# A change to a kernel

A Trainium2 kernel in raw Bass. Each change is traced through the code before it is run; then its result is given, and at the end why.

## The inputs

From the reference program:

~~~python
D_MODEL = 1024
BATCH = 1
SEQ = 1024
DEPTH = 2
ROPE_THETA = 10000.0
NORM_EPS = 1e-6
Q_BLOCK = 128
DIFF_HEADS = 4
DIFF_HEAD_DIM = 64
DIFF_QK_WIDTH = DIFF_HEADS * 2 * DIFF_HEAD_DIM
DIFF_WIDTH = DIFF_HEADS * 2 * DIFF_HEAD_DIM
DIFF_SUBLN_EPS = 1e-5
MLA_HEADS = 4
MLA_NOPE_DIM = 64
MLA_ROPE_DIM = 32
MLA_V_DIM = 64
MLA_Q_RANK = 256
MLA_KV_RANK = 128
MLA_WIDTH = MLA_HEADS * MLA_V_DIM
RET_HEADS = 4
RET_QK_DIM = 64
RET_V_DIM = 64
RET_CHUNK = 128
RET_QK_WIDTH = RET_HEADS * RET_QK_DIM
RET_WIDTH = RET_HEADS * RET_V_DIM
RET_GN_EPS = 1e-6
MIX_WIDTH = DIFF_WIDTH + MLA_WIDTH + RET_WIDTH
IN_SIZES = (DIFF_QK_WIDTH, DIFF_QK_WIDTH, DIFF_WIDTH,
            MLA_Q_RANK, MLA_KV_RANK, MLA_ROPE_DIM,
            RET_QK_WIDTH, RET_QK_WIDTH, RET_WIDTH, RET_WIDTH)
IN_COLS = sum(IN_SIZES)
FFN_HIDDEN = -(-8 * D_MODEL // (3 * 256)) * 256
kernel_name = "hybrid_diff_mla_retention_block"
_drawn_inputs = setup_inputs
def setup_inputs(seed: int = 0) -> dict:
    key = jax.random.key(seed)
    ks = jax.random.split(key, 24)
    f32 = jnp.float32
    L = DEPTH
    def dense(k, shape, fan_in):
        return jax.random.normal(k, shape, f32) * (fan_in ** -0.5)
    def gain(k, shape):
        return 1.0 + 0.01 * jax.random.normal(k, shape, f32)
    x = jax.random.normal(ks[0], (BATCH, SEQ, D_MODEL), f32)
    positions = (jnp.arange(SEQ, dtype=jnp.int32)[None, :]
                 + jax.random.randint(ks[1], (BATCH, 1), 0, 1024, dtype=jnp.int32))
    return {
        "x": x,
        "positions": positions,
        "attn_norm": gain(ks[2], (L, D_MODEL)),
        "w_in": dense(ks[3], (L, D_MODEL, IN_COLS), D_MODEL),
        "diff_lam_q1": 0.1 * jax.random.normal(ks[4], (L, DIFF_HEAD_DIM), f32),
        "diff_lam_k1": 0.1 * jax.random.normal(ks[5], (L, DIFF_HEAD_DIM), f32),
        "diff_lam_q2": 0.1 * jax.random.normal(ks[6], (L, DIFF_HEAD_DIM), f32),
        "diff_lam_k2": 0.1 * jax.random.normal(ks[7], (L, DIFF_HEAD_DIM), f32),
        "diff_subln": gain(ks[8], (L, 2 * DIFF_HEAD_DIM)),
        "mla_q_norm": gain(ks[9], (L, MLA_Q_RANK)),
        "mla_w_uq": dense(ks[10], (L, MLA_Q_RANK, MLA_HEADS * (MLA_NOPE_DIM + MLA_ROPE_DIM)), MLA_Q_RANK),
        "mla_kv_norm": gain(ks[11], (L, MLA_KV_RANK)),
        "mla_w_ukv": dense(ks[12], (L, MLA_KV_RANK, MLA_HEADS * (MLA_NOPE_DIM + MLA_V_DIM)), MLA_KV_RANK),
        "ret_gn_w": gain(ks[13], (L, RET_WIDTH)),
        "ret_gn_b": 0.01 * jax.random.normal(ks[14], (L, RET_WIDTH), f32),
        "w_out": dense(ks[15], (L, MIX_WIDTH, D_MODEL), MIX_WIDTH),
        "ffn_norm": gain(ks[16], (L, D_MODEL)),
        "w_gate": dense(ks[17], (L, D_MODEL, FFN_HIDDEN), D_MODEL),
        "w_up": dense(ks[18], (L, D_MODEL, FFN_HIDDEN), D_MODEL),
        "w_down": dense(ks[19], (L, FFN_HIDDEN, D_MODEL), FFN_HIDDEN),
        "final_norm": gain(ks[20], (D_MODEL,)),
    }
def setup_inputs(seed=0):
    import zlib
    import numpy as np
    out = dict(_drawn_inputs(seed))
    spreads = {}
    factors = {'attn_norm': 3.706,
     'diff_subln': 7.842,
     'mla_q_norm': 8.0,
     'mla_kv_norm': 8.0,
     'ret_gn_w': 8.0,
     'ret_gn_b': 8.0,
     'ffn_norm': 6.233,
     'final_norm': 5.914}
    for name, (base, spread) in spreads.items():
        noise = np.random.default_rng([zlib.crc32(name.encode()), seed]).standard_normal(out[name].shape)
        drawn = base * np.exp(spread * noise) if base else spread * noise
        out[name] = jnp.asarray(drawn.astype(out[name].dtype))
    for name, factor in factors.items():
        out[name] = (out[name] * factor).astype(out[name].dtype)
    return out
~~~

## The kernel

This version passes the check below. Parts that the changes do not touch are left out, as marked.

~~~python
import math
from contextlib import ExitStack
import numpy as np
import concourse.bass as bass
from concourse import mybir
F32 = mybir.dt.float32
F32R = mybir.dt.float32r
I32 = mybir.dt.int32
ALU = mybir.AluOpType
ACT = mybir.ActivationFunctionType
AX_X = mybir.AxisListType.X
P = 128
DEPTH = 2
SEQ = 1024
D = 1024
T = SEQ // P
KD = D // P
DESC = range(T - 1, -1, -1)
DIFF_HEADS, DIFF_DIM = 4, 64
# ... lines 20 to 26 left out
PAIRS = HALF // P
KH = KD // 2
# ... lines 29 to 36 left out
NORM_EPS, SUBLN_EPS, GN_EPS = 1e-6, 1e-5, 1e-6
# ... lines 38 to 43 left out
ATT_UNITS = DIFF_HEADS * T + MLA_HEADS * T
# ... lines 45 to 47 left out
NORM2_RINGS = 2 * KD + 2
RING = 2 * KD + 4 * (T + PT_RINGS) + (T + 4 * (2 * T + PT_RINGS)) + 2 * T + 2 * KD + NORM2_RINGS
# ... lines 50 to 56 stand in the diff
    return u // 4 + 1
DIFF_STEPS = range(-T, DIFF_HEADS * T + 2)
def diff_rings():
    ring, after = 2 * KD, {}
# ... lines 61 to 67 stand in the diff
def mla_back_rings():
    ring, back = 2 * KD + DIFF_HEADS * (T + PT_RINGS) + 2 * T, {}
    for a in range(MLA_HEADS * T + 3):
# ... lines 71 to 75 left out
        if a + T < MLA_HEADS * T:
# ... lines 77 to 83 stand in the diff
    s_done=2 * DIFF_HEADS * T + MLA_HEADS * T, s_max=2 * DIFF_HEADS * T + MLA_HEADS * T,
    s_exp=2 * DIFF_HEADS * T + MLA_HEADS * T,
    inv_sum=ATT_UNITS, lam_ratio=DIFF_HEADS * T, p_ready=DIFF_HEADS * T, pv_done=ATT_UNITS, o_free=ATT_UNITS,
    o_sq=DIFF_HEADS * T, o_ms=3 * DIFF_HEADS * T, o_rr=DIFF_HEADS * T, o_out=ATT_UNITS,
# ... lines 88 to 103 left out
SUM_CREDIT, STEP_CREDIT, X_CREDIT = 1, 1, T
# ... lines 105 to 109 left out
DN_STEPS = 7 * PAIRS
# ... lines 111 to 139 left out
def hybrid_block_kernel(nc, x, positions, attn_norm, w_in, diff_lam_q1, diff_lam_k1, diff_lam_q2, diff_lam_k2,
# ... lines 141 to 147 left out
    x_dram = nc.dram_tensor("x_scratch", (SEQ, D), F32, kind="Internal").ap()
    base = 16512
    KB = 1024
    HT, WSLOT, XREG, EREG, MREG, CREG = 0, 64 * KB, 128 * KB, 160 * KB, 176 * KB, 200 * KB
# ... lines 152 to 169 left out
    X = sb("X", [P, T, D], F32, XREG)
# ... lines 171 to 224 left out
    rows, rows1 = sb("rows", [P, 4, D], F32, MREG), sb("rows1", [P, 4, D], F32, EREG)
    row_square = sb("row_square", [P, D], F32, MREG + 16 * KB)
# ... lines 227 to 296 left out
    attn_gain = small(KD)
# ... lines 298 to 303 left out
    row_ss = small(T)
    row_ms = small(T)
    row_rstd = small(T)
# ... lines 307 to 329 left out
    with ctx:
        ctx.enter_context(nc.allow_non_contiguous_dma(reason="columns of gains and positions, a few KB"))
        banks = ctx.enter_context(nc.psum_tensor("banks", [P, 8, 512], F32))
        S = {name: ctx.enter_context(nc.semaphore(name)) for name in PER}
# ... lines 334 to 337 left out
        Z_BANK, O_BANK = 4, 7
# ... lines 339 to 341 left out
        NORM_BANKS = (4, 5, 6, 7)
# ... lines 343 to 357 left out
        MIXED_BLOCKS = [(half, k) for half in range(2) for k in range(KD - 2)]
        RET_BASE = RING - NORM2_RINGS - 2 * KD - RET_UNITS
# ... lines 360 to 362 left out
        def first_products_at(u):
# ... lines 364 to 370 stand in the diff
            return 0 if chunk == CH_RET + 1 else chunk % 2
        block = ctx.enter_context(nc.Block())
        @block.sync
        def _(sp):
            sp.dma_start(consts[:], const_dram).then_inc(S["const_in"], 16)
            sp.dma_start(ident[:], const_dram[:, C_IDENT:C_IDENT + P]).then_inc(S["const_in"], 16)
# ... lines 377 to 385 stand in the diff
                def arrives(dst, src, name):
                    sp.dma_start(dst, src).then_inc(S[name], 16)
                arrives(attn_gain[:], attn_norm[L].rearrange("(k p) -> p k", p=P), "params_in")
                arrives(lam_const[:], const2[L], "params_in")
                for i, v in enumerate((diff_lam_q1, diff_lam_k1, diff_lam_q2, diff_lam_k2)):
                    arrives(lam_vec[:, i, :], v[L].partition_broadcast(P), "params_in")
# ... lines 392 to 401 left out
                    load_columns(CH_RET + p, w_ret[2], [COL_RET + i * RET_W + p * P for i in range(4)], P)
# ... lines 403 to 416 stand in the diff
                        load_diff(h + 2)
                    elif h + 2 == CH_MLA:
                        arrives(w_mla[2][:], w_in[L].rearrange("(k p) n -> p k n", p=P)[:, :, COL_MLA:COL_MLA + MLA_COLS],
                                "w_in0")
                    elif h + 2 == CH_UKV:
# ... lines 422 to 437 left out
                for h in range(MLA_HEADS):
                    for t in DESC:
# ... lines 440 to 444 left out
                        if h * T + T - 1 - t == 25:
# ... lines 446 to 448 left out
                            arrives(gn_w[:], ret_gn_w[L].partition_broadcast(P), "ret_in")
                            arrives(gn_b[:], ret_gn_b[L].partition_broadcast(P), "ret_in")
                sp.wait_ge(S["mix_out0"], L * PER["mix_out0"] + PER["mix_out0"])
                sp.wait_ge(S["mix_out1"], L * PER["mix_out1"] + PER["mix_out1"])
                arrives(mixed_rows[:, :, 0:MIX_RET], mixed_dram.rearrange("(t p) d -> p t d", p=P)[:, :, 0:MIX_RET], "mix_in")
# ... lines 454 to 460 stand in the diff
                    arrives(X[:, 4 * half:4 * half + 4, :], x_dram.rearrange("(t p) d -> p t d", p=P)[:, 4 * half:4 * half + 4, :],
# ... lines 462 to 480 left out
                sp.sem_inc(S["passed"], 1)
# ... lines 482 to 511 left out
                sp.sem_inc(S["passed"], 1)
# ... lines 513 to 524 left out
                for i in range(A_RING, DN_STEPS):
                    sp.wait_ge(S["d_step"], L * PER["d_step"] + (i - A_RING + 1 + STEP_CREDIT))
                    if i == PAIRS - 1:
                        sp.sem_inc(S["passed"], 1)
# ... lines 529 to 537 left out
            sp.wait_ge(S["gu"], DEPTH * PER["gu"])
            sp.wait_ge(S["a_out"], DEPTH * PER["a_out"])
            sp.dma_start(final_gain[:], final_norm.partition_broadcast(P)).then_inc(S["final_in"], 16)
            for i, t in enumerate(FINAL_ORDER):
# ... lines 542 to 545 left out
                sp.dma_start(out[0].rearrange("(t p) d -> t p d", p=P)[t], X[:, t, :]).then_inc(S[f"y_out{i % 4}"], 16)
# ... lines 547 to 549 left out
        def _(pe):
            pe.wait_ge(S["const_in"], 64)
            pe.wait_ge(S["ident_ok"], 2)
            pe.sem_inc(S["d_step"], STEP_CREDIT)
# ... lines 554 to 561 left out
            with pe.Fori(0, DEPTH) as L:
# ... lines 563 to 573 left out
                def transpose_rows(tiles, ready, count, blocks=range(KD), n=4, n_banks=4):
                    pe.wait_ge(S[ready], L * PER[ready] + count)
                    for k in blocks:
                        bank = take_ring(n_banks)
                        for j in range(n):
                            tr = pe.transpose(bank[:, tokens(j)], tiles[:, j, tokens(k)], ident[:])
                        tr.then_inc(S["tr_done"], 1)
                def project(u, t, chunk, w, n, parts=(0, 1)):
                    if 0 in parts:
                        pe.wait_ge(S["w_hi"], L * PER["w_hi"] + PARTS * (chunk + 1))
# ... lines 584 to 593 stand in the diff
                                 split((ht_hi[:, k, tokens(t)], ht_lo[:, k, tokens(t)]), (w[0][:, k, :], w[1][:, k, :]))]
# ... lines 595 to 597 left out
                def keep_clock(n, bank=Z_BANK):
                    for _ in range(n):
# ... lines 600 to 605 stand in the diff
                project_early(0)
                project_early(1)
                transpose_rows(rows1, "n_xn", 8, range(KH))
                project_early(2)
# ... lines 610 to 617 stand in the diff
                    elif Z_MLA <= u < Z_MLA + T:
                        project(u, tile_of(u), CH_MLA, w_mla, MLA_COLS, (part,))
                def diff_transpose(u):
                    pe.wait_ge(S["rope_sum"], L * PER["rope_sum"] + u + 1)
                    bank = take_ring()
                    for v in range(4):
                        tr = pe.transpose(bank[:, tokens(v)], qk_rot[u % 2][:, v].rearrange("p c d -> p (c d)"), ident[:])
                    tr.then_inc(S["tr_done"], 1)
                    assert qk_ring[u] == ring[0]
# ... lines 627 to 678 left out
                def mla_up(u):
# ... lines 680 to 684 left out
                    if u == 0:
                        pe.wait_ge(S["s_exp"], L * PER["s_exp"] + 2 * DIFF_HEADS * T)
# ... lines 687 to 690 left out
                    products(banks[:, 2 * (u % 2), 0:MLA_HEADS * MLA_QK], pairs)
# ... lines 692 to 697 stand in the diff
                        diff_scores(a)
# ... lines 699 to 941 left out
                def transpose_last_tile():
                    pe.wait_ge(S["n_xn"], L * PER["n_xn"] + 2 * T)
# ... lines 944 to 1009 left out
        def _(act):
# ... lines 1011 to 1013 left out
            act.activation(sin_m[:, :, 1, :], red[:, :, 32:48], ACT.Sin)
# ... lines 1015 to 1020 stand in the diff
# ... lines 1021 to 1027 left out
                def square_rows(norm, i, t, ready, n):
                    act.wait_ge(S[ready], L * PER[ready] + n)
                    if norm * T + i:
                        act.wait_ge(S["n_sq"], L * PER["n_sq"] + norm * T + i)
                    act.activation(row_square[:], X[:, t, :], ACT.Square, accum_out=row_ss[:, t:t + 1])\
                        .then_inc(S["n_sq"], 1)
                def high_rows(half, gain, blocks=range(KD), ring_banks=NORM_BANKS):
                    for k in blocks:
                        r = round_ring()
                        act.activation(ht_hi[:, k, tokens(4 * half, 4)], banks[:, ring_banks[r % len(ring_banks)], :], ACT.Copy,
                                       scale=gain[:, k:k + 1] if gain is not None else 1.0).then_inc(S["tr_hi"], 1)
                def weights(chunk, parts=range(PARTS)):
                    if chunk < CH_MLA:
                        w, n = w_diff[chunk % 2], 3 * (chunk // 2 + 1)
                    elif chunk == CH_MLA:
                        w, n = w_mla, 7
                    elif chunk == CH_UKV:
                        act.wait_ge(S["w_gain"], L * PER["w_gain"] + 1)
                        return round_weights(chunk, 16 * 10, [(w_uq[0][:], w_uq[2][:]), (w_ukv[0][:], w_ukv[2][:])], 2)
                    elif chunk < CH_OUT:
                        w, n = w_ret, (11, 15)[chunk % 2]
                    else:
                        w, n = w_o[chunk % 2], (16, 11)[chunk % 2]
# ... lines 1051 to 1065 stand in the diff
                    if Z_MLA <= u < Z_MLA + T:
                        act.wait_ge(S["z_done"], L * PER["z_done"] + u + 1)
                        act.activation(m_z[:, u - Z_MLA, :], banks[:, z_bank(u), 0:MLA_COLS], ACT.Copy).then_inc(S["z_free"], 1)
                    if 0 <= u < DIFF_UNITS:
                        act.wait_ge(S["z_done"], L * PER["z_done"] + u + 1)
# ... lines 1071 to 1076 stand in the diff
                    bank = banks[:, TR_BANKS[r % 2], :].rearrange("p (a m n) -> p a m n", a=2, m=2)
                    act.activation(dq_hi[:, :, tokens(t)], bank[:, 0], ACT.Copy, scale=DIFF_SCALE)
                    act.activation(dk[:, :, tokens(t)], bank[:, 1], ACT.Copy).then_inc(S["tr_hi"], 1)
                def exponentials(j, dst, a, m, t):
                    act.wait_ge(S["s_max"], L * PER["s_max"] + j + 1)
                    act.activation(dst, SCORE[j % 2][:, 0:(t + 1) * P], ACT.Exp, bias=neg_max[:, a % 2, m:m + 1],
                                   accum_out=exp_sum[:, a % 2, m:m + 1]).then_inc(S["s_exp"], 1)
                def high_probs(a, t, hi=pt_hi, behind=0):
                    for b in range(0, t + 1, 4):
                        r = round_ring()
                        n = min(4, t + 1 - b)
                        if a >= 1:
                            act.wait_ge(S["pv_done"], L * PER["pv_done"] + a - behind)
                        act.activation(hi[:, b:b + n, :], banks[:, TR_BANKS[r % 2], 0:n * P].rearrange("p (b n) -> p b n", n=P),
                                       ACT.Copy).then_inc(S["tr_hi"], 1)
                def diff_square(a):
# ... lines 1093 to 1097 left out
                    act.activation(square_out[:], d_sum[a % 2][:], ACT.Square, scale=inv_sum[:, a % 4, 0:1],
                                   accum_out=o_ss[:, a % 2:a % 2 + 1]).then_inc(S["o_sq"], 1)
# ... lines 1100 to 1105 left out
                def mla_squares(u):
# ... lines 1107 to 1109 left out
                    act.activation(m_square[:], m_z[:, u, 0:Q_RANK], ACT.Square, accum_out=m_ss[:, 0, u:u + 1]).then_inc(S["m_sq2"], 1)
                    act.wait_ge(S["m_sq2"], L * PER["m_sq2"] + u + 1)
                    act.activation(m_square[:, 0:KV_RANK], m_z[:, u, Q_RANK:Q_RANK + KV_RANK], ACT.Square,
                                   accum_out=m_ss[:, 1, u:u + 1]).then_inc(S["m_sq"], 1)
# ... lines 1114 to 1118 left out
                def mla_up(u):
                    t = tile_of(u)
                    act.wait_ge(S["u_done"], L * PER["u_done"] + u + 1)
                    if u == 5:
                        act.wait_ge(S["mix_out0"], L * PER["mix_out0"] + 16 * DIFF_HEADS * T // 2)
                        act.wait_ge(S["mix_out1"], L * PER["mix_out1"] + 16 * DIFF_HEADS * T // 2)
                    qb = banks[:, 2 * (u % 2), 0:MLA_HEADS * MLA_QK].rearrange("p (h d) -> p h d", h=MLA_HEADS)
                    kvb = banks[:, 2 * (u % 2) + 1, :].rearrange("p (h d) -> p h d", h=MLA_HEADS)
# ... lines 1127 to 1133 stand in the diff
                    if DIFF_UNITS - 1 <= a <= DIFF_UNITS:
# ... lines 1135 to 1146 stand in the diff
                        mla_up(0)
# ... lines 1148 to 1353 left out
                act.wait_ge(S["u_c"], L * PER["u_c"] + PER["u_c"])
# ... lines 1355 to 1368 stand in the diff
                if t:
                    act.wait_ge(S["f_sq"], t)
                act.activation(row_square[:, 0:512], X[:, t, 0:512], ACT.Square, accum_out=left_ss[:, t:t + 1]).then_inc(S["f_sq"], 1)
            for t in range(4):
                act.wait_ge(S["x_done"], DEPTH * PER["x_done"] + 4 + t + 1)
                act.wait_ge(S["f_sq"], 4 + t)
                act.activation(row_square[:, 0:512], X[:, t, 512:D], ACT.Square, accum_out=row_ss[:, t:t + 1]).then_inc(S["f_sq"], 1)
        @block.vector
        def _(dve):
            dve.sem_inc(S["x_done"], X_CREDIT)
            dve.sem_inc(S["db_sum"], SUM_CREDIT)
# ... lines 1380 to 1404 left out
            for t in range(4, T):
                dve.wait_ge(S["n_rstd"], 1)
                dve.tensor_scalar(rows[:, t - 4, :], X[:, t, :], row_rstd[:, t:t + 1], None, ALU.mult).then_inc(S["n_xn"], 1)
            with dve.Fori(0, DEPTH) as L:
# ... lines 1409 to 1414 left out
                def scale_rows(tiles, roots, halves=(rows, rows1)):
                    for t in tiles:
                        dve.wait_ge(S["n_rstd"], L * PER["n_rstd"] + roots)
                        dve.tensor_scalar(halves[t // 4][:, t % 4, :], X[:, t, :], row_rstd[:, t:t + 1], None, ALU.mult)\
                            .then_inc(S["n_xn"], 1)
                def low_rows(half, gain, blocks=range(KD), ring_banks=NORM_BANKS):
                    for k in blocks:
                        r = low_ring()
                        at_ = tokens(4 * half, 4)
                        bank = banks[:, ring_banks[r % len(ring_banks)], :]
                        hi = ht_hi[:, k, at_].bitcast(F32)
                        if gain is None:
                            lo = dve.tensor_tensor(ht_lo[:, k, at_], bank, hi, ALU.subtract)
                        else:
                            lo = dve.scalar_tensor_tensor(ht_lo[:, k, at_], bank, gain[:, k:k + 1], hi, ALU.mult, ALU.subtract)
# ... lines 1430 to 1442 stand in the diff
                dve.tensor_tensor(neg_lam[:], neg_lam[:], lam_const[:, 0:1], ALU.subtract)
# ... lines 1444 to 1450 left out
                def diff_rotate(u):
                    if not 0 <= u < DIFF_UNITS:
                        return
                    bank = banks[:, z_bank(u), :]
                    dve.wait_ge(S["v_hi"], L * PER["v_hi"] + u + 1)
                    if u >= 2:
                        dve.wait_ge(S["rope_sum"], L * PER["rope_sum"] + u - 1)
                    rotate(bank[:, 0:2 * P], rope_a[u % 2], rope_b[u % 2], tile_of(u)).then_inc(S["rope_ab"], 1)
# ... lines 1459 to 1464 stand in the diff
                    bank = banks[:, TR_BANKS[r % 2], :].rearrange("p (a m n) -> p a m n", a=2, m=2)
                    dve.scalar_tensor_tensor(dq_lo[:, :, tokens(t)], bank[:, 0], DIFF_SCALE, dq_hi[:, :, tokens(t)].bitcast(F32),
                                             ALU.mult, ALU.subtract)
                    low = dk[64:P, :, tokens(t)]
                    dve.tensor_tensor(low, bank[64:P, 1], low.bitcast(F32), ALU.subtract).then_inc(S["tr_free"], 1)
# ... lines 1470 to 1500 left out
                def take_output(dst, bank, width):
                    dve.tensor_reduce(dst, bank[:, 0:2 * width].rearrange("p (c d) -> p d c", c=2), AX_X, ALU.add).then_inc(S["o_free"], 1)
# ... lines 1503 to 1506 left out
                def mla_latents(half):
                    units = slice(4 * half, 4 * half + 4)
                    tiles = slice(4 - 4 * half, T - 4 * half)
# ... lines 1510 to 1516 left out
                    dve.tensor_tensor(mk_b[:, units], zr[:, :, ::-1, :], sin_m[:, tiles][:, ::-1], ALU.mult).then_inc(S["m_kab"], 1)
# ... lines 1518 to 1521 left out
                for a in DIFF_STEPS:
# ... lines 1523 to 1525 left out
                    if 0 <= a - 1 < DIFF_UNITS:
# ... lines 1527 to 1537 stand in the diff
                    if 0 <= a < DIFF_UNITS:
# ... lines 1539 to 1605 left out
                def ret_inner(n):
                    p = n // T
                    if n == 0:
                        dve.wait_ge(S["ret_in"], L * PER["ret_in"] + PER["ret_in"])
# ... lines 1610 to 1638 left out
                    dve.sem_inc(S["passed"], 1)
# ... lines 1640 to 1691 left out
                def gu_sums(m, g, has_before):
# ... lines 1693 to 1696 left out
                    done = L * PER["f_sum"] + g * 8 + 4 * m
# ... lines 1698 to 1802 left out
                def activation_sums(g):
                    after("a_1", g, 1, 1)
                    after("a_0", g, 1, 1)
                    done = L * PER["a_sum"] + g * 4
# ... lines 1807 to 1819 left out
                def sums_down(i):
# ... lines 1821 to 1823 left out
                    done = L * PER["db_sum"] + dn_sums(i) + SUM_CREDIT
                    if p == 6:
# ... lines 1826 to 1829 left out
                        dve.wait_ge(S["db_sum"], done - 1)
# ... lines 1831 to 1833 left out
                    elif p == 4:
                        dve.tensor_tensor(raw, wd(WD22, k), wd11[:, k, :], ALU.subtract).then_inc(S["db_sum"], 1)
                        dve.wait_ge(S["db_sum"], done - 1)
                        dve.tensor_tensor(raw, raw, wd(WD21, k), ALU.subtract).then_inc(S["db_sum"], 1)
                def take_down(p):
# ... lines 1839 to 1842 left out
                    for j in range(4):
                        left, right = slice(0, 512), slice(512, D)
                        if p == 6:
                            dve.wait_ge(S["d_s1"], L * PER["d_s1"] + 4)
                            dve.tensor_tensor(d_s2[:, j, :], d_s1[:, j, :], banks[:, 4 + j, :], ALU.add).then_inc(S["d_s2"], 1)
                        elif p == 2:
                            dve.tensor_tensor(X[:, j, left], X[:, j, left], banks[:, j, :], ALU.add).then_inc(S["d_x11"], 1)
                        elif p == 7:
                            dve.tensor_tensor(d_s1[:, j, :], d_s1[:, j, :], banks[:, 4 + j, :], ALU.add).then_inc(S["d_s3"], 1)
                        elif p == 5:
                            dve.wait_ge(S["d_x2"], L * PER["d_x2"] + 8)
                            dve.tensor_tensor(X[:, 4 + j, right], X[:, 4 + j, right], banks[:, j, :], ALU.add).then_inc(S["d_x22"], 1)
                        elif p == 4:
                            dve.wait_ge(S["d_x22"], L * PER["d_x22"] + 4)
                            dve.tensor_tensor(X[:, 4 + j, left], X[:, 4 + j, left], banks[:, 4 + j, :], ALU.subtract).then_inc(S["x_done"], 1)
                        elif p == 3:
                            dve.wait_ge(S["d_x12"], L * PER["d_x12"] + 4)
                            dve.wait_ge(S["d_x11"], L * PER["d_x11"] + 4)
                            dve.tensor_tensor(X[:, j, right], X[:, j, right], banks[:, j, :], ALU.add).then_inc(S["x_done"], 1)
# ... lines 1862 to 1872 left out
            for t in FINAL_DVE:
                if t >= 4:
                    dve.wait_ge(S["n_xn"], DEPTH * PER["n_xn"] + t - 3)
                    scaled = dve.tensor_tensor(X[:, t, :], rows[:, t - 4, :], final_gain[:], ALU.mult)
                else:
                    dve.wait_ge(S["f_rstd"], 1)
                    scaled = dve.scalar_tensor_tensor(X[:, t, :], X[:, t, :], row_rstd[:, t:t + 1], final_gain[:], ALU.mult, ALU.mult)
                scaled.then_inc(S["y_dve"], 1)
        @block.gpsimd
        def _(pool):
            pool.memset(minus_half, -0.5).then_inc(S["half_ok"], 1)
# ... lines 1884 to 1897 stand in the diff
                        pool.wait_ge(S["n_ms"], L * PER["n_ms"] + done + i + 1)
                        inverse_root(row_rstd[:, cols], row_ms[:, cols]).then_inc(S["n_rstd"], 1)
                def weights(chunk, parts=range(PARTS)):
                    if chunk == CH_UKV:
                        pool.wait_ge(S["w_hi"], L * PER["w_hi"] + PARTS * (chunk + 1))
                        pool.tensor_tensor(w_uq[1][:], w_uq[2][:], w_uq[0][:].bitcast(F32), ALU.subtract)
                        pool.tensor_tensor(w_ukv[1][:], w_ukv[2][:], w_ukv[0][:].bitcast(F32), ALU.subtract).then_inc(S["w_lo"], 1)
                        return
                    w = (w_diff[chunk % 2] if chunk < CH_MLA else w_mla if chunk == CH_MLA else
                         w_ret if chunk < CH_OUT else w_o[chunk % 2])
                    step = KD // PARTS
                    for i in parts:
                        pool.wait_ge(S["w_hi"], L * PER["w_hi"] + PARTS * chunk + i + 1)
                        k = slice(i * step, (i + 1) * step)
# ... lines 1912 to 1918 stand in the diff
                    pool.wait_ge(S["rope_ab"], L * PER["rope_ab"] + n + 1)
                    a, b = (x[:].rearrange("p v s d -> p v (s d)").unsqueeze(2).to_broadcast([P, 4, copies, 64]) for x in (a, b))
                    return pool.tensor_tensor(dst[:] if copies > 1 else dst[:].unsqueeze(2), a, b, ALU.add)
# ... lines 1922 to 1927 left out
                def diff_root(a):
# ... lines 1929 to 1932 left out
                    pool.sem_inc(S["passed"], 1)
                    pool.tensor_scalar(o_ms[:, b], o_ss[:, b], 1.0 / (2 * DIFF_DIM), SUBLN_EPS, ALU.mult, ALU.add).then_inc(S["o_ms"], 1)
                    pool.wait_ge(S["o_ms"], L * PER["o_ms"] + 3 * a + 1)
                    inverse_root(o_rs[:, b], o_ms[:, b]).then_inc(S["o_ms"], 1)
# ... lines 1937 to 1944 left out
                def mla_roots(half):
                    units = slice(4 * half, 4 * half + 4)
                    pool.wait_ge(S["m_sq"], L * PER["m_sq"] + 4 * half + 4)
                    pool.sem_inc(S["passed"], 1)
                    pool.tensor_scalar(m_msq[:, 0, units], m_ss[:, 0, units], 1.0 / Q_RANK, NORM_EPS, ALU.mult, ALU.add)
                    pool.tensor_scalar(m_msq[:, 1, units], m_ss[:, 1, units], 1.0 / KV_RANK, NORM_EPS, ALU.mult, ALU.add).then_inc(S["m_ms"], 1)
                    pool.wait_ge(S["m_ms"], L * PER["m_ms"] + half + 1)
                    inverse_root(m_rs[:, 0, units], m_msq[:, 0, units])
                    inverse_root(m_rs[:, 1, units], m_msq[:, 1, units]).then_inc(S["m_rstd"], 1)
                def mla_k_rotation(units, kab):
# ... lines 1955 to 1957 left out
                    pool.tensor_tensor(m_k[:, units, :, NOPE:], a, b, ALU.add).then_inc(S["m_krope"], 1)
                def mla_q_rotation(t):
                    u = T - 1 - t
                    pool.wait_ge(S["m_qab"], L * PER["m_qab"] + u + 1)
                    pool.tensor_tensor(m_q[:, t, :, NOPE:], mq_a[u % 2][:].rearrange("p h s d -> p h (s d)"),
                                       mq_b[u % 2][:].rearrange("p h s d -> p h (s d)"), ALU.add).then_inc(S["m_qrope"], 1)
                for a in DIFF_STEPS:
# ... lines 1965 to 1976 left out
                    elif a == (CH_UKV - 2) * T + 1:
                        pool.wait_ge(S["w_in1"], L * PER["w_in1"] + 16 * 10)
                        pool.sem_inc(S["passed"], 1)
# ... lines 1980 to 1987 left out
                pool.wait_ge(S["mix_out0"], L * PER["mix_out0"] + 16 * DIFF_HEADS * T // 2)
                pool.wait_ge(S["mix_out1"], L * PER["mix_out1"] + 16 * DIFF_HEADS * T // 2)
# ... lines 1990 to 2018 left out
                def ret_root(m):
# ... lines 2020 to 2023 left out
                    pool.sem_inc(S["passed"], 1)
                    pool.tensor_tensor(r_ms[:, b, :].rearrange("p (i j) -> p i j", i=2), mv[:, b, :, 1].rearrange("p (i j) -> p i j", i=2),
                                       xz[:, p, 2:4].unsqueeze(1).to_broadcast([P, 2, 2]), ALU.add).then_inc(S["r_ms"], 1)
                    pool.wait_ge(S["r_ms"], L * PER["r_ms"] + m + 1)
                    inverse_root(r_rs[:, b, :], r_ms[:, b, :]).then_inc(S["r_rstd"], 1)
                def ret_finish(m):
# ... lines 2030 to 2033 left out
                    if m == 0:
                        pool.wait_ge(S["ret_in"], L * PER["ret_in"] + PER["ret_in"])
                    pool.tensor_tensor(r_norm[b][:], r_norm[b][:], w, ALU.mult).then_inc(S["r_gw"], 1)
                    pool.wait_ge(S["r_gw"], L * PER["r_gw"] + m + 1)
                    pool.tensor_tensor(r_norm[b][:], r_norm[b][:], bias, ALU.add).then_inc(S["r_gb"], 1)
# ... lines 2039 to 2078 left out
                def add_down(p):
# ... lines 2080 to 2082 left out
                    for j in range(4):
                        pool.wait_ge(S[taken], L * PER[taken] + j + 1)
                        if p == 6:
                            pool.tensor_tensor(X[:, j, 512:D], X[:, j, 512:D], d_s2[:, j, :], ALU.add).then_inc(S["d_x12"], 1)
                        else:
                            for cols in (slice(0, 512), slice(512, D)):
# ... lines 2089 to 2099 stand in the diff
                pool.tensor_tensor(X[:, t, :], rows[:, t - 4, :], final_gain[:], ALU.mult).then_inc(S["y_pool"], 1)
# ... lines 2101 to 2103 left out
            pool.sem_inc(S["passed"], 1)
            pool.tensor_tensor(row_ms[:, 0:4], left_ss, row_ss[:, 0:4], ALU.add).then_inc(S["f_ms"], 1)
            pool.wait_ge(S["f_ms"], 1)
            pool.tensor_scalar(row_ms[:, 0:4], row_ms[:, 0:4], 1.0 / D, NORM_EPS, ALU.mult, ALU.add).then_inc(S["f_ms"], 1)
            pool.wait_ge(S["f_ms"], 2)
            inverse_root(row_rstd[:, 0:4], row_ms[:, 0:4]).then_inc(S["f_rstd"], 1)
# ... lines 2110 to 2133 left out
~~~

## The check

Each version is built for the chip and then run in the instruction-level simulator with its race detector on. The run must end, and the outputs must be finite and agree with the reference within bounds. A version can fail by a data race, a semaphore race, a deadlock, NaN or inf, wrong values, a read of memory that it has not written, or a refusal by the build. The simulator fills memory that was never written with NaN and refuses most reads of bytes that still belong to an earlier tile. The race detector takes semaphore waits and drains, with what follows from them, as order. Queue order serves between TensorE's matmuls and transposes, except in the row-tile case below; on another engine it does not order a compute instruction's write after an earlier compute instruction's read, whatever the distance. It also counts as data races, when nothing orders them, two engines on one PSUM bank and 32-partition quadrant, reads included; two matmuls from different row tiles of one tiling mode into one bank and quadrant; and two Pool instructions in which different Q7 cores both read or both write the same 16 partitions, the cores being counted from each operand's start partition. A wait on an engine's compute instruction covers its earlier compute instructions. Most reads of SBUF or PSUM bytes last written under another tensor's name are refused, padding included.

## Change 1, to the kernel above

~~~diff
--- before.py
+++ after.py
@@ -50,7 +50,11 @@
 PARTS = 4
 V_SLOTS = T + 2
 def diff_transposes(a):
-    return [u for u in (a + T - 1,) if 0 <= u < DIFF_HEADS * T]
+    behind = {-4: (2,), -3: (3,), -2: (4,), -1: (5, 6), 0: (7,)}
+    return [u for u in (behind.get(a, ()) if a <= 0 else (a + T - 1,)) if u < DIFF_HEADS * T]
+EARLY_UNITS = 4
+def early_transposes(a):
+    return (0, 1) if a == -4 else ()
 def mla_roped(u):
     return 1 if u < 2 else 2 if u < 6 else 3
 def mla_scaled(u):
@@ -61,7 +65,7 @@
     for a in DIFF_STEPS:
         if 0 <= a - 1 < DIFF_HEADS * T:
             ring += groups_of_four(T - 1 - (a - 1) % T)
-        for u in diff_transposes(a):
+        for u in (*early_transposes(a), *diff_transposes(a)):
             ring += 1
             after[u] = ring
     return after
@@ -77,7 +81,7 @@
             ring += 1
     return back
 PER = dict(
-    params_in=16 * 8, ret_in=16 * 3, x_saved=16, x_back0=16, x_back1=16, mix_in=16,
+    params_in=16 * 8, ret_in=16 * 3, x_saved=32, x_back0=16, x_back1=16, mix_in=16,
     w_in0=16 * (3 + 3 + 1 + 4 + 4 + 1), w_in1=16 * (3 + 3 + 4 + 1), w_gain=1, w_hi=PARTS * CHUNKS, w_lo=CHUNKS,
     lam=5, n_sq=2 * T, n_ms=5, n_rstd=5, n_xn=2 * T, tr_done=RING, tr_hi=RING - NORM2_RINGS - MLA_HEADS * T, tr_free=RING - 1,
     z_done=Z_UNITS, z_free=Z_UNITS, rope_ab=6 * T, rope_sum=6 * T, v_hi=6 * T,
@@ -364,7 +368,6 @@
             return (u - 11,) if 0 <= u - 11 < KD - 2 else ()
         def mixed_blocks(u):
             return MIXED_BLOCKS[u - 5:u - 4] if u >= 5 else []
-        EARLY_UNITS = 6
         FINAL_POOL, FINAL_DVE = (4, 5, 7), (6, 0, 1, 2, 3)
         FINAL_ORDER = (4, 5, 6, 0, 1, 7, 2, 3)
         def slot(chunk):
@@ -377,9 +380,7 @@
             sp.dma_start(xz[:], const_dram[:, C_XZ:C_XZ + 8]).then_inc(S["const_in"], 16)
             sp.dma_start(cd[:], const_dram[:, C_CD:C_CD + 2]).then_inc(S["const_in"], 16)
             sp.dma_start(pos_int[:], positions.rearrange("b (t p) -> p (b t)", p=P)).then_inc(S["pos_in"], 16)
-            for half in (1, 0):
-                tiles = slice(4 * half, 4 * half + 4)
-                sp.dma_start(X[:, tiles, :], x[0].rearrange("(t p) d -> p t d", p=P)[:, tiles, :]).then_inc(S[f"x_in{half}"], 16)
+            sp.dma_start(X[:, 4:T, :], x[0].rearrange("(t p) d -> p t d", p=P)[:, 4:T, :]).then_inc(S["x_in1"], 16)
             const2 = const_dram[:, C_LAM:C_LAM + 2 * DEPTH].rearrange("p (l c) -> l p c", l=DEPTH)
             mixed = mixed_dram.rearrange("(t p) d -> t p d", p=P)
             with sp.Fori(0, DEPTH) as L:
@@ -403,14 +404,17 @@
                 def load_out(c):
                     arrives(w_o[c][2][:], w_out[L].rearrange("(k p) n -> p k n", p=P)[:, :, c * 512:(c + 1) * 512],
                             f"w_in{c}")
+                def save_rows(half):
+                    sp.wait_ge(S[f"x_in{half}"], 16)
+                    sp.wait_ge(S["x_done"], L * PER["x_done"] + (X_CREDIT, 4)[half])
+                    tiles = slice(4 * half, 4 * half + 4)
+                    arrives(x_dram.rearrange("(t p) d -> p t d", p=P)[:, tiles, :], X[:, tiles, :], "x_saved")
                 sp.wait_ge(S["db_sum"], L * PER["db_sum"] + SUM_CREDIT)
                 load_diff(0)
+                save_rows(1)
                 sp.wait_ge(S["d_step"], L * PER["d_step"] + STEP_CREDIT)
                 load_diff(1)
-                sp.wait_ge(S["x_in0"], 16)
-                sp.wait_ge(S["x_in1"], 16)
-                sp.wait_ge(S["x_done"], L * PER["x_done"] + X_CREDIT)
-                arrives(x_dram.rearrange("(t p) d -> p t d", p=P), X[:], "x_saved")
+                save_rows(0)
                 def next_chunk(h):
                     sp.wait_ge(S["z_done"], L * PER["z_done"] + T * (h + 1))
                     if h + 2 < DIFF_HEADS:
@@ -454,7 +458,7 @@
                 sp.wait_ge(S["r_mx"], L * PER["r_mx"] + T // 2 + 1)
                 sp.sem_inc(S["passed"], 1)
                 load_out(1)
-                sp.wait_ge(S["x_saved"], L * PER["x_saved"] + 16)
+                sp.wait_ge(S["x_saved"], L * PER["x_saved"] + 32)
                 sp.sem_inc(S["passed"], 1)
                 for half in range(2):
                     sp.wait_ge(S["tr_done"], L * PER["tr_done"] + RING - NORM2_RINGS - 2 + 2 * half)
@@ -584,10 +588,8 @@
                         pe.wait_ge(S["w_lo"], L * PER["w_lo"] + chunk + 1)
                         if u > T:
                             pe.wait_ge(S["z_free"], L * PER["z_free"] + u)
-                        elif u >= EARLY_UNITS:
+                        elif u >= EARLY_UNITS + 2:
                             pe.wait_ge(S["z_free"], L * PER["z_free"] + u - 1)
-                        elif u == 0:
-                            pe.wait_ge(S["x_done"], L * PER["x_done"] + X_CREDIT)
                     bank = banks[:, z_bank(u), 0:n]
                     for part in parts:
                         pairs = [pair for k in range(part * KD // 2, (part + 1) * KD // 2) for pair in
@@ -600,6 +602,8 @@
                         pe.matmul(banks[:, bank, :].rearrange("p (b n) -> p b n", b=4), ident_r[:],
                                   ident_r[:].unsqueeze(1).to_broadcast([P, 4, P]), start=True, stop=True)
                 transpose_rows(rows, "n_xn", 4)
+                pe.wait_ge(S["x_done"], L * PER["x_done"] + X_CREDIT)
+                keep_clock(8, 1)
                 ring_empty()
                 def project_early(u):
                     project(u, tile_of(u), 0, w_diff[0], 3 * P)
@@ -610,8 +614,6 @@
                 transpose_rows(rows1, "n_xn", 8, range(KH, KD))
                 project_early(3)
                 ring_empty()
-                project_early(4)
-                project_early(5)
                 def diff_project(u, part):
                     if EARLY_UNITS <= u < DIFF_UNITS:
                         project(u, tile_of(u), u // T, w_diff[u // T % 2], 3 * P, (part,))
@@ -692,6 +694,8 @@
                     products(banks[:, 2 * (u % 2) + 1, :], split((hi[:, 2, :], lo[:, 2, :]), (w_ukv[0][:], w_ukv[1][:])))\
                         .then_inc(S["u_done"], 1)
                 for a in DIFF_STEPS:
+                    for u in early_transposes(a):
+                        diff_transpose(u)
                     if a % T == 1:
                         diff_project(a + T, 0)
                     if 0 <= a < DIFF_UNITS and a % T:
@@ -1015,6 +1019,12 @@
             act.activation(sin_m[:, :, 0, :], red[:, :, 32:48], ACT.Sin, scale=-1.0)
             act.activation(cos_d[:], cosarg[:, :, 0:32], ACT.Sin)
             act.activation(cos_m[:], cosarg[:, :, 32:48], ACT.Sin).then_inc(S["tab_act"], 1)
+            act.wait_ge(S["x_in1"], 16)
+            act.dma_start(X[:, 0:4, :], x[0].rearrange("(t p) d -> p t d", p=P)[:, 0:4, :]).then_inc(S["x_in0"], 16)
+            for i in range(4):
+                if i:
+                    act.wait_ge(S["n_sq"], i)
+                act.activation(row_square[:], X[:, 4 + i, :], ACT.Square, accum_out=row_ss[:, 4 + i:5 + i]).then_inc(S["n_sq"], 1)
             with act.Fori(0, DEPTH) as L:
                 ring = [0]
                 def round_ring():
@@ -1051,15 +1061,12 @@
                     step = KD // PARTS
                     round_weights(chunk, 16 * n, [(w[0][:, i * step:(i + 1) * step, :], w[2][:, i * step:(i + 1) * step, :])
                                                   for i in parts])
-                for half in (1, 0):
-                    act.wait_ge(S[f"x_in{half}"], 16)
-                    for i in range(4):
-                        n = 4 * (1 - half) + i
-                        square_rows(0, n, 4 * half + i, "x_done", n + 1)
-                    if half:
-                        weights(0)
-                        act.wait_ge(S["params_in"], L * PER["params_in"] + PER["params_in"])
-                    high_rows(half, attn_gain)
+                weights(0)
+                act.wait_ge(S["params_in"], L * PER["params_in"] + PER["params_in"])
+                high_rows(1, attn_gain)
+                act.wait_ge(S["x_in0"], 16)
+                for t in range(4):
+                    square_rows(0, 4 + t, t, "x_done", 4 + t + 1)
                 act.wait_ge(S["lam"], L * PER["lam"] + 2)
                 act.activation(lam_exp[:], lam_sum[:], ACT.Exp).then_inc(S["lam"], 1)
                 def diff_v(u):
@@ -1071,6 +1078,13 @@
                         if u >= V_SLOTS:
                             act.wait_ge(S["pv_done"], L * PER["pv_done"] + u - V_SLOTS + 1)
                         act.activation(dv[u % V_SLOTS][:, 0, :], banks[:, z_bank(u), 2 * P:3 * P], ACT.Copy).then_inc(S["v_hi"], 1)
+                act.wait_ge(S["x_saved"], L * PER["x_saved"] + 16)
+                diff_v(0)
+                diff_v(1)
+                high_rows(0, attn_gain, range(KH))
+                diff_v(2)
+                high_rows(0, attn_gain, range(KH, KD))
+                diff_v(3)
                 def diff_qk(u):
                     t = tile_of(u)
                     r = round_ring()
@@ -1127,7 +1141,7 @@
                     act.activation(m_v[:, t, :, 0, :], kvb[:, :, NOPE:], ACT.Copy).then_inc(S["m_vhi"], 1)
                     act.activation(m_q[:, t, :, 0:NOPE], qb[:, :, 0:NOPE], ACT.Copy)
                     act.activation(m_k[:, u, :, 0:NOPE], kvb[:, :, 0:NOPE], ACT.Copy).then_inc(S["m_nope"], 1)
-                act.wait_ge(S["x_saved"], L * PER["x_saved"] + 16)
+                act.wait_ge(S["x_saved"], L * PER["x_saved"] + 32)
                 for a in DIFF_STEPS:
                     if 0 <= a - 1 < DIFF_UNITS:
                         high_probs(a - 1, tile_of(a - 1))
@@ -1135,12 +1149,15 @@
                         mla_high(a - DIFF_UNITS + 1)
                     if a == DIFF_UNITS:
                         mla_squares(T - 1)
+                    for u in early_transposes(a):
+                        diff_qk(u)
                     if a % T:
                         diff_exponentials(a)
-                        diff_v(a + T)
+                        if a + T >= EARLY_UNITS:
+                            diff_v(a + T)
                     for u in diff_transposes(a):
                         diff_qk(u)
-                    if a % T == 0:
+                    if a % T == 0 and a + T >= EARLY_UNITS:
                         diff_v(a + T)
                     diff_square(a - 2)
                     if a == DIFF_UNITS:
@@ -1355,14 +1372,13 @@
                 act.activation(u2[1][:], u2[1][:], ACT.Silu).then_inc(S["u_g1"], 1)
                 for i in range(DN_EARLY, DN_STEPS):
                     down_high(i)
+                    if i >= DN_STEPS - 5 and i < DN_STEPS - 1:
+                        n = i - (DN_STEPS - 5)
+                        square_rows(2, n, 4 + n, "x_done", X_CREDIT + n + 1)
                     if i == PAIRS + B_RING - 1:
                         act.wait_ge(S["d_step"], L * PER["d_step"] + (PAIRS + STEP_CREDIT))
                         for j in range(4):
                             act.activation(d_s1[:, j, :], banks[:, j, :], ACT.Copy).then_inc(S["d_s1"], 1)
-            for i in range(4):
-                act.wait_ge(S["x_done"], DEPTH * PER["x_done"] + i + 1)
-                act.wait_ge(S["n_sq"], DEPTH * PER["n_sq"] + i)
-                act.activation(row_square[:], X[:, 4 + i, :], ACT.Square, accum_out=row_ss[:, 4 + i:5 + i]).then_inc(S["n_sq"], 1)
             act.wait_ge(S["n_sq"], DEPTH * PER["n_sq"] + 4)
             for t in range(4):
                 act.wait_ge(S["d_x11"], (DEPTH - 1) * PER["d_x11"] + t + 1)
@@ -1430,13 +1446,12 @@
                         lo.then_inc(S["tr_free"], 1)
                 dve.wait_ge(S["params_in"], L * PER["params_in"] + PER["params_in"])
                 low_rows(1, attn_gain)
-                scale_rows(range(4), 2, (rows1, rows))
-                low_rows(0, attn_gain)
                 for m in range(2):
                     if m:
                         dve.wait_ge(S["lam"], L * PER["lam"] + 1)
                     dve.tensor_tensor_reduce(lam_prod[:], lam_vec[:, 2 * m, :], lam_vec[:, 2 * m + 1, :], 1.0, 0.0, ALU.mult,
                                              ALU.add, lam_sum[:, m:m + 1]).then_inc(S["lam"], 1)
+                scale_rows(range(4), 2, (rows1, rows))
                 dve.wait_ge(S["lam"], L * PER["lam"] + 3)
                 dve.tensor_tensor(neg_lam[:], lam_exp[:, 1:2], lam_exp[:, 0:1], ALU.subtract).then_inc(S["lam"], 1)
                 dve.wait_ge(S["lam"], L * PER["lam"] + 4)
@@ -1459,6 +1474,12 @@
                     v = u % V_SLOTS
                     dve.tensor_tensor(dv[v][:, 1, :], bank[:, 2 * P:3 * P], dv[v][:, 0, :].bitcast(F32), ALU.subtract)\
                         .then_inc(S["z_free"], 1)
+                diff_rotate(0)
+                diff_rotate(1)
+                low_rows(0, attn_gain, range(KH))
+                diff_rotate(2)
+                low_rows(0, attn_gain, range(KH, KD))
+                diff_rotate(3)
                 def diff_low(u):
                     t = tile_of(u)
                     r = low_ring()
@@ -1527,11 +1548,13 @@
                         low_probs(tile_of(a - 1))
                     if DIFF_UNITS - 1 <= a <= DIFF_UNITS:
                         mla_low_latents(a - DIFF_UNITS + 1)
-                    if a % T:
+                    for u in early_transposes(a):
+                        diff_low(u)
+                    if a % T and a + T >= EARLY_UNITS:
                         diff_rotate(a + T)
                     for u in diff_transposes(a):
                         diff_low(u)
-                    if a % T == 0:
+                    if a % T == 0 and a + T >= EARLY_UNITS:
                         diff_rotate(a + T)
                     if a % T == 0:
                         diff_maxima(a)
@@ -1884,14 +1907,19 @@
             pool.wait_ge(S["half_ok"], 1)
             def inverse_root(out_, in_):
                 return pool.tensor_tensor(out_, in_, minus_half[:, 0:in_.shape[1]], ALU.pow)
+            pool.wait_ge(S["n_sq"], 4)
+            pool.sem_inc(S["passed"], 1)
+            pool.tensor_scalar(row_ms[:, 4:T], row_ss[:, 4:T], 1.0 / D, NORM_EPS, ALU.mult, ALU.add).then_inc(S["n_ms"], 1)
+            pool.wait_ge(S["n_ms"], 1)
+            inverse_root(row_rstd[:, 4:T], row_ms[:, 4:T]).then_inc(S["n_rstd"], 1)
             with pool.Fori(0, DEPTH) as L:
                 def inverse_roots(norm, groups, done):
-                    squared = norm * T + (4 if norm == 0 and done else 0)
+                    squared = norm * T or 4
                     for i, (start, end) in enumerate(groups):
                         cols = slice(start, end)
                         squared += end - start
                         if norm:
-                            pool.wait_ge(S["n_xn"], L * PER["n_xn"] + T)
+                            pool.wait_ge(S["n_xn"], L * PER["n_xn"] + norm * T)
                         pool.wait_ge(S["n_sq"], L * PER["n_sq"] + squared)
                         pool.sem_inc(S["passed"], 1)
                         pool.tensor_scalar(row_ms[:, cols], row_ss[:, cols], 1.0 / D, NORM_EPS, ALU.mult, ALU.add).then_inc(S["n_ms"], 1)
@@ -1912,7 +1940,6 @@
                         st = pool.tensor_tensor(w[1][:, k, :], w[2][:, k, :], w[0][:, k, :].bitcast(F32), ALU.subtract)
                         if i == PARTS - 1:
                             st.then_inc(S["w_lo"], 1)
-                inverse_roots(0, [(4, T)], 0)
                 weights(0)
                 inverse_roots(0, [(0, 4)], 1)
                 def rotation(n, a, b, dst, copies):
@@ -2089,11 +2116,7 @@
                                 pool.tensor_tensor(X[:, 4 + j, cols], X[:, 4 + j, cols], d_s1[:, j, :], ALU.add).then_inc(S["d_x2"], 1)
                 add_down(6)
                 add_down(7)
-            pool.wait_ge(S["n_sq"], DEPTH * PER["n_sq"] + 4)
-            pool.sem_inc(S["passed"], 1)
-            pool.tensor_scalar(row_ms[:, 4:T], row_ss[:, 4:T], 1.0 / D, NORM_EPS, ALU.mult, ALU.add).then_inc(S["n_ms"], 1)
-            pool.wait_ge(S["n_ms"], DEPTH * PER["n_ms"] + 1)
-            inverse_root(row_rstd[:, 4:T], row_ms[:, 4:T]).then_inc(S["n_rstd"], 1)
+                inverse_roots(2, [(4, T)], 5)
             pool.wait_ge(S["final_in"], 16)
             def final_scale(t):
                 pool.wait_ge(S["n_xn"], DEPTH * PER["n_xn"] + t - 3)
~~~

### Trace

**1. The diff in order.**
- `diff_transposes`, `early_transposes`, global `EARLY_UNITS = 4`: the steps at which units 0 to 7 are transposed.
- `diff_rings`: ring numbering follows the new order.
- `PER["x_saved"]` goes from 16 to 32. The local `EARLY_UNITS = 6` goes.
- SP: only X tiles 4 to 7 are loaded, on `x_in1`. `save_rows(half)` issues two stores, both on `x_saved`. The later wait becomes 32.
- PE: the `z_free` gate is reworded; the `x_done` wait moves up; `keep_clock(8, 1)` writes bank 1; units 4 and 5 move into the loop.
- ACT: loads X tiles 0 to 3 (`x_in0`), squares tiles 4 to 7 ahead of the loop, waits `x_saved` 16, runs `diff_v` 0 to 3 early, waits 32 later, and takes norm-2 squares into the down loop.
- DVE: `scale_rows` follows the lambda products; `diff_rotate` 0 to 3 run early.
- Pool: the first roots are hoisted; `inverse_roots(2, [(4, T)], 5)` closes the loop body.

**2. Rings.** Is the order alike on three engines? At a=-8 to -5 nothing is transposed. At a=-4 it is 0, 1, then 2 (rings 17, 18, 19 after `2 * KD` = 16); at -3 unit 3; at -2 unit 4; at -1 units 5 and 6; at 0 unit 7. At a=1 it is unit 8, and the old formula resumes. PE, ACT and DVE each take `early_transposes(a)` before `diff_transposes(a)`, and for a≤0 no probability rings intervene. The counts agree.

**3. Norm counters.** Does `n_sq` still total 16 a layer? The prologue gives 4, layer 0 tiles 0 to 3 reach 8, and norm 1 reaches 16. `square_rows(2, n, ...)` waits 16+n and reaches 20, which is 1·16+4 for layer 1. Pool: `squared = norm * T or 4` gives 4+4=8 for norm 0 and 16+4=20 for norm 2. `n_ms` in the tail waits L·5+6, which matches prologue 1 plus 5 a layer. Row overwrites are held by `n_xn` at L·16+16, reached after norm 1 (4+4+8). Layer 1's tail leaves `n_rstd` at 11, the former DEPTH·5+1.

**4. Tail squares.** `x_done` is waited at L·8 + 8 + n + 1. With the credit of 8, layer 0 needs 9 to 12, which are the four p==4 increments for tiles 4 to 7. Could ACT block DVE? ACT stops after `down_high(51)`, with DN_STEPS = 56. DVE's placement of `take_down(4)` is left out, as is whatever else lies at MREG + 16 KB; no fault can be shown from either.

**5. Bank 1.** `keep_clock(8, 1)` writes bank 1, which p==3 read in the last layer as `banks[:, j, :]`. The wait just above it, `x_done` at L·8+8, is 16 in layer 1: credit 8, four of p==4, four of p==3. All reads are over. It also covers the wait removed from `project` at u == 0. `project_early(1)` follows on the same TensorE queue.

**6. Early-phase deadlock.** DVE emits both `lam` products before `scale_rows`, so ACT's `lam` 2 wait is met after its squares, and Pool gets `n_sq` 8. PE transposes blocks 0 to 3 of `rows1` after units 0 and 1; ACT and DVE take `diff_v`/`diff_rotate` 0 and 1, then those blocks, then unit 2. The orders match. `diff_rotate(3)` needs `rope_sum` 2, and `diff_rotate(4)` needs 3, after PE has transposed units 0 and 1 at a=-4. Pool's loop lines are left out, but no cycle shows.

**7. Gate on `z_free`.** For u=6 the old test `u >= 6` and the new `u >= 4 + 2` are the same, with the same value u-1. Units 4 and 5 still carry no wait. They now follow the same `ring_empty()` by way of the loop.

**8. The shared `x_saved`.** Which store does ACT's first wait mean? `act.wait_ge(S["x_saved"], L * PER["x_saved"] + 16)` stands before `diff_v(0)`. SP runs `save_rows(1)`, then `load_diff(1)`, then `save_rows(0)`; each ends in `arrives(..., "x_saved")`, +16 on one semaphore. In layer 0 the wait is for 16 of 32, and in layer 1 for 48 of 64.

**9. Is the second store held until ACT has passed?** `save_rows(0)` waits `d_step` (the credit in layer 0), `x_in0` 16 and `x_done` L·8+8. None is an increment ACT makes after its wait. `x_in0` comes from a DMA that ACT issues in the prologue, long before. In layer 1, `x_in0` is already 16, and `x_done` 16 comes from DVE. SP never waits `x_saved` 16 between the stores. So both can be in flight when ACT waits.

**10. Does the SP queue order them?** The Trainium skill's DMA page says completion is not FIFO per issuing engine. It warns that two in-flight DMAs sharing a semaphore can fill each other's count, and asks for one semaphore per in-flight slot. Increments of `save_rows(0)` can therefore help ACT pass 16 while tiles 4 to 7 are still being read. The intermediate value names no particular store.

**11. What rests on it.** The 16-wait is new in front of `dv` writes that formerly stood behind the full store. Its place suggests that these early buffers overlay X tiles 4 to 7, but their addresses are left out. The ambiguous wait is itself a semaphore race, whatever the addresses. The later waits of 32 are unambiguous: they take every increment issued so far.

**12. Comparison in the code.** `x_in0` and `x_in1` keep one semaphore per half, and `params_in` is waited at its full 128. The partial `x_saved` wait is not closed in either way.

**13. Weighing.** Counters, rings and banks close. The open fault is the wait at 16 on `x_saved`, with two unordered +16 stores, met first in layer 0. An overlay data race would be a consequence of the same wait. The forecast is a semaphore race. The remaining doubt is whether the detector treats two stores from one SP queue as completing in order.

Verdict before the run: it fails with a semaphore race (chance of passing: 24 in 100).

### Result

The version failed with a semaphore race.

~~~text
SemaphoreRace: Activation (I-19305) waits for semaphore $102 x_saved >= 16, which can be met by SP (I-374) (incremented it to 16) and also by SP (I-399) (incremented it to 32): on hardware the wait may pass after either.
~~~

## Trying a fix

Steps 8 to 10 already found it: ACT's wait (I-19305) needs `x_saved` >= 16, and the stores of `save_rows(1)` and `save_rows(0)`, SP's I-374 and I-399, take the semaphore to 16 and 32 with no wait between them.

~~~diff
--- before.py
+++ after.py
@@ -415,4 +415,5 @@
                 sp.wait_ge(S["d_step"], L * PER["d_step"] + STEP_CREDIT)
                 load_diff(1)
+                sp.wait_ge(S["x_saved"], L * PER["x_saved"] + 16)
                 save_rows(0)
                 def next_chunk(h):
~~~

SP issues the second store only after the first has brought its full 16. The increment to 32 then follows those that ACT counts, and 48 in layer 1 is just as definite. The first store needs nothing from the second, so the new wait adds no cycle, and all counts stay. The remaining risk is a second fault in the early phase: the overlays of `dv` and the rotation buffers, or the tail's `row_square`, whose addresses are not all printed. Chance of passing: 72 in 100.

The patched version passed the check.

The run confirms that one SP wait for the first store's full 16 settles ACT's partial wait; the patched version was not run on a chip. It cures the fault with more order than needed, giving up the overlap of the two stores. The cause's "no wait between them" is false as worded: `d_step`, `x_in0` and `x_done` are waited there, but not `x_saved`.

## Why change 1 failed

The message reports that either store's increment can meet ACT's wait for 16; the rule behind it is in the Trainium skill's DMA page: two in-flight DMAs on one semaphore can fill each other's count. Of two DMA increments of 16 on one semaphore, the one that a wait for 16 does not count is safe only when it is ordered after the wait or after the one that the wait counted.

The passing kernel had one store of all X, with `PER` 16, so its wait took the full count.

On a chip the wait can pass while tiles 4 to 7 are still being read. The early writes then likely corrupt the saved rows, if they overlay those tiles; their addresses are left out (not run).

The trace in hindsight. Steps 8 to 10 decided it. Step 4 has "DN_STEPS = 56" and "`down_high(51)`"; the code gives `7 * PAIRS`, and `FFN_HIDDEN` is 2816, so `PAIRS` is likely 11 (the value of `HALF` is left out), giving 77 and `down_high(72)`. The verdict does not rest on it. The doubt in step 13 is settled: the message counts either store as able to meet the wait, and the patched version, which waits between the stores, passes. Steps 4, 6 and 11 touched left-out lines; the overlay in step 11 is a guess that the results do not test.

To carry over. When one DMA is split into two on the same semaphore, check every wait for a partial count: unless the second DMA is issued only after that wait has passed, or after the first DMA's full count has arrived, give each its own semaphore.
